# A change to a kernel

A Trainium2 kernel in Tile. Each change is traced through the code before it is run; then its result is given, and at the end why.

## The inputs

From the reference program:

~~~python
D_MODEL = 1024
BATCH = 1
SEQ = 256
DEPTH = 2
D_MIX = D_MODEL
S5_WIDTH = D_MIX // 2
S5_GROUP_CH = 16
S5_GROUPS = S5_WIDTH // S5_GROUP_CH
S5_STATE = 64
S5_CHUNK = 128
GLA_WIDTH = D_MIX - S5_WIDTH
GLA_HEADS = 4
GLA_DK = GLA_WIDTH // 2
GLA_HEAD_K = GLA_DK // GLA_HEADS
GLA_HEAD_V = GLA_WIDTH // GLA_HEADS
GLA_GATE_RANK = 16
GLA_GATE_TAU = 16.0
GLA_CHUNK = 64
IN_SPLITS = (S5_WIDTH, S5_WIDTH + GLA_DK, S5_WIDTH + 2 * GLA_DK, S5_WIDTH + 2 * GLA_DK + GLA_WIDTH, S5_WIDTH + 2 * GLA_DK + 2 * GLA_WIDTH)
IN_COLS = S5_WIDTH + 2 * GLA_DK + 2 * GLA_WIDTH + GLA_GATE_RANK
D_FF = 7 * D_MODEL // 2
N_EXPERTS = 8
TOP_K = 2
N_DENSE = (DEPTH + 1) // 2
N_MOE = DEPTH // 2
DN_ALPHA = (2.0 * DEPTH) ** 0.25
DN_BETA = (8.0 * DEPTH) ** -0.25
N_MOD = 6
MOD_STD = 0.1
LN_EPS = 1e-5
RMS_EPS = 1e-6
kernel_name = 'hymba_s5_gla_deepnorm_moe_trunk'
~~~

The reference program's inputs, by name, type and shape:

~~~text
x: float32 [1, 256, 1024]
c: float32 [1, 1024]
mod_w: float32 [2, 1024, 6144]
mod_b: float32 [2, 6144]
w_in: float32 [2, 1024, 2064]
w_out: float32 [2, 1024, 1024]
s5_lam_re: float32 [2, 32, 64]
s5_lam_im: float32 [2, 32, 64]
s5_log_dt: float32 [2, 32]
s5_b_re: float32 [2, 32, 64, 16]
s5_b_im: float32 [2, 32, 64, 16]
s5_c_re: float32 [2, 32, 16, 64]
s5_c_im: float32 [2, 32, 16, 64]
s5_d: float32 [2, 512]
s5_w_glu: float32 [2, 512, 512]
s5_b_glu: float32 [2, 512]
gla_w_alpha_up: float32 [2, 16, 256]
gla_b_alpha: float32 [2, 256]
gla_head_gain: float32 [2, 512]
ln_mix_g: float32 [2, 1024]
ln_mix_b: float32 [2, 1024]
ffn_w_gate: float32 [1, 1024, 3584]
ffn_w_up: float32 [1, 1024, 3584]
ffn_w_down: float32 [1, 3584, 1024]
moe_w_router: float32 [1, 1024, 8]
moe_b_router: float32 [1, 8]
moe_w_gate: float32 [1, 8, 1024, 3584]
moe_w_up: float32 [1, 8, 1024, 3584]
moe_w_down: float32 [1, 8, 3584, 1024]
ln_ffn_g: float32 [2, 1024]
ln_ffn_b: float32 [2, 1024]
~~~

## The kernel

This version passes the check below. Parts that the changes do not touch are left out, as marked.

~~~python
import math
from contextlib import ExitStack
import numpy as np
import concourse.bass as bass
import concourse.tile as tile
from concourse import mybir
from concourse._compat import with_exitstack
F32 = mybir.dt.float32
F32R = mybir.dt.float32r
I32 = mybir.dt.int32
AF = mybir.ActivationFunctionType
ALU = mybir.AluOpType
AX = mybir.AxisListType
PSUM = bass.MemoryType.PSUM
P = 128
T = 256
D = 1024
DFF = 3584
NE = 8
ALPHA = 4.0 ** 0.25
LN_EPS = 1e-5
RMS_EPS = 1e-6
LVL = (16, 8, 4, 2, 1, 0)
MAGIC = 1.5 * 2.0 ** 23
# ... lines 25 to 49 left out
    def __getitem__(self, i):
        if not isinstance(i, tuple):
            return list.__getitem__(self, i)
        s = i[1]
        o = s.start // 1024
        return list.__getitem__(self, o)[:, s.start - 1024 * o:s.stop - 1024 * o]
class Trunk:
    def __init__(self, ctx, tc, a):
        self.tc, self.nc, self.a = tc, tc.nc, a
        nc = tc.nc
        self.cst = ctx.enter_context(tc.tile_pool(name="cst", bufs=1))
        self.ring = ctx.enter_context(tc.tile_pool(name="ring", bufs=3))
        self.rings = [self.ring] * 3
        self.nraw = 0
        self.psum = ctx.enter_context(tc.tile_pool(name="psum", bufs=2, space=PSUM))
        self.dbg = a.get("dbg", {})
        cc = self.cst.tile([P, 848], F32, name="cc")
# ... lines 67 to 74 left out
        self.ones = self.cst.tile([P, P], F32, name="ones")
# ... lines 76 to 78 left out
    def bank(self, role):
        return self.psum.tile([P, 512], F32, name="bk" + role, tag="bk" + role)
    def mark(self, label):
        if "marks" in self.a:
            self.a["marks"].append((label, self.nc.get_next_instruction_name()))
    def debug(self, name, ap):
        if name in self.dbg:
            self.nc.sync.dma_start(self.dbg[name], ap)
    def slot(self):
        pool = self.rings[self.nraw % len(self.rings)]
        self.nraw += 1
        return pool.tile([P, 2048], F32, name="raw", tag="raw")
    def raw(self, src):
        t = self.slot()
        self.nc.sync.dma_start(t.rearrange("p (a b) -> p a b", a=src.shape[1]), src)
        return t
    def colunit(self, w, kh, c0, n=512):
        return w[512 * kh:512 * kh + 512, c0:c0 + n].rearrange("(k p) c -> p k c", p=P)
    def rowunit(self, w, r0):
        return w[r0:r0 + 256, :].rearrange("(k p) c -> p k c", p=P)
    def split(self, src, hi, lo):
        nc = self.nc
        nc.scalar.activation(hi, src, AF.Copy)
        nc.vector.tensor_tensor(lo, src, hi.bitcast(F32), op=ALU.subtract)
    def hilo(self, src):
        r = self.raw(src)
        wh, wl = Halves(), Halves()
        for h in range(2):
            wh.append(self.hlp.tile([P, 1024], F32R, name="wh", tag="wh", bufs=4))
            wl.append(self.hlp.tile([P, 1024], F32R, name="wl", tag="wl", bufs=4))
            self.split(r[:, 1024 * h:1024 * h + 1024], wh[h], wl[h])
        return wh, wl
    def load_cols(self, l):
        nc, a = self.nc, self.a
        q = nc.scalar if l == 0 else nc.gpsimd
        rows = self.tp.tile([P, P], F32, name=f"rows{l}", tag="rows")
        col = self.cst.tile([P, 98], F32, name=f"col{l}")
# ... lines 116 to 127 left out
    def init_mod(self):
        nc = self.nc
        cr = self.tp.tile([8, P], F32, name="c_rows")
# ... lines 131 to 134 left out
        ca = self.cst.tile([P, 8], F32, name="c_act")
        nc.scalar.activation(ca, ps[:, 0:8], AF.Silu)
        cz = self.cst.tile([P, 8, 32], F32, name="c_pad")
# ... lines 138 to 140 left out
        self.modc = {l: self.cst.tile([P, 4, 8], F32, name=f"modc{l}") for l in (0, 1)}
        yield
    def mod_units(self, l, which):
        return [self.raw(self.colunit(self.a["mod_w"][l], n % 2, 512 * (2 * which + n // 2))) for n in range(4)]
    def mod_pe(self, l, chunk, row, units):
        nc = self.nc
        ps = self.bank("m")
        for kh in range(2):
            u = units.pop(0) if units else self.raw(self.colunit(self.a["mod_w"][l], kh, 512 * chunk))
            for q in range(4):
                nc.tensor.matmul(ps[32 * q:32 * q + 32, :], self.c_pad[:, 4 * kh + q, :], u[:, 512 * q:512 * q + 512],
                                 start=(kh == 0), stop=(kh == 1), skip_group_check=True, tile_position=(0, 32 * q))
        nc.scalar.activation(row, ps, AF.Copy)
    def mod_dve(self, l, chunk, row, kh):
        nc = self.nc
        u = self.raw(self.colunit(self.a["mod_w"][l], kh, 512 * chunk))
        for q in range(4):
            k = 4 * kh + q
            src = u[:, 512 * q:512 * q + 512]
            if k == 0:
                nc.vector.tensor_scalar(row, src, self.c_act[:, 0:1], None, op0=ALU.mult)
            else:
                nc.vector.scalar_tensor_tensor(row, src, self.c_act[:, k:k + 1], row, op0=ALU.mult, op1=ALU.add)
    def mod(self, l, which, on_pe, units=None):
# ... lines 165 to 167 left out
        if gate:
            g = self.gtp.tile([P, D], F32, name=f"gt{l}{which}", tag="gt")
# ... lines 170 to 172 left out
        rows = [self.modp.tile([P, 512], F32, name="mrow", tag="mrow", bufs=2) for _ in range(2)]
# ... lines 174 to 200 left out
    def vexp(self, x, n, m1, tag):
        nc = self.nc
        V = lambda nm: self.tp.tile([P, n], F32, name=f"ve_{nm}{tag}")
# ... lines 204 to 213 left out
        e2 = self.tp.tile([P, n], I32, name=f"ve_e2{tag}")
# ... lines 215 to 224 left out
    def cmul(self, ore, oim, ar, ai, br, bi, t, eng=None):
        e = eng or self.nc.vector
        e.tensor_tensor(t[0], ar, br, op=ALU.mult)
        e.tensor_tensor(t[1], ai, bi, op=ALU.mult)
        e.tensor_tensor(t[2], ar, bi, op=ALU.mult)
        e.tensor_tensor(t[3], ai, br, op=ALU.mult)
        e.tensor_tensor(ore, t[0], t[1], op=ALU.subtract)
        e.tensor_tensor(oim, t[2], t[3], op=ALU.add)
    def s5_load(self, l):
# ... lines 234 to 236 left out
        rows = tp.tile([64, P], F32, name="s5rows")
# ... lines 238 to 241 left out
        ld = tp.tile([48, 2], F32, name="s5ld")
# ... lines 243 to 246 left out
        crow = tp.tile([P, 2, 4, 64], F32, name="s5crow", tag="s5crow")
# ... lines 248 to 250 left out
    def s5_tables(self, l):
        nc, a, tp = self.nc, self.a, self.tp
        V = nc.vector
# ... lines 254 to 259 left out
        par = tp.tile([P, 4, 16], F32, name="s5par")
# ... lines 261 to 265 left out
        bm = tp.tile([P, 2, 16, 16], F32, name="s5bm", tag="s5bm")
        nc.scalar.activation(bm, pb.rearrange("p (h a j) -> p a j h", h=16, a=2), AF.Copy)
        yield
        cm = tp.tile([P, 2, 16, 16], F32, name="s5cm")
# ... lines 270 to 275 left out
        N16 = lambda nm: tp.tile([P, 16], F32, name="s5_" + nm)
# ... lines 277 to 294 left out
        un = tp.tile([P, 2, 16], F32, name="s5un")
        pw = tp.tile([P, 2, 4, 16], F32, name="s5pw")
# ... lines 297 to 317 left out
        s4 = tp.tile([P, 4, 2, 16], F32, name="s5s4")
# ... lines 319 to 323 left out
        sc = [tp.tile([P, 16, 16], F32, name=f"s5sc{k}") for k in range(4)]
        bb = tp.tile([P, 2, 16, 16], F32, name="s5bb")
# ... lines 326 to 328 left out
        cp = self.tab.tile([P, 2, 16, 4, 32], F32, name="s5cp")
        c0 = tp.tile([P, 2, 16, 32], F32, name="s5c0", tag="s5bm")
        G = nc.gpsimd
        bps = [tp.tile([P, 8, 4, 32], F32, name=f"s5bp{n}") for n in range(2)]
# ... lines 333 to 336 left out
        gc = [tp.tile([P, 16, 16], F32, name=f"s5gc{k}") for k in range(4)]
# ... lines 338 to 341 left out
        nci = tp.tile([P, 16, 16], F32, name="s5nci")
# ... lines 343 to 354 left out
        bst = self.tab.tile([P, 16, 2, P], F32, name="s5bst")
        tri = self.tab.tile([P, 16, 4, 32], F32, name="s5tri")
# ... lines 357 to 391 left out
        e2, e4 = [tp.tile([P, 2, 16], F32, name=f"s5e{n}") for n in (2, 4)]
# ... lines 393 to 397 left out
        rot = self.tab.tile([P, 2, 16, 64], F32, name="s5rot")
# ... lines 399 to 401 left out
        e_4 = self.tab.tile([P, 16], F32, name="s5dec")
# ... lines 403 to 407 left out
        while n < 64:
# ... lines 409 to 418 left out
            if n < 64:
                nx = tp.tile([P, 2, 16], F32, name=f"s5st{n}")
# ... lines 421 to 431 left out
        dg = tp.tile([P, 16, 32], F32, name="s5dg", tag="s5crow")
# ... lines 433 to 438 left out
    def s5_state(self, l, uS):
        nc, wk, V = self.nc, self.wk, self.nc.vector
        t = self.s5
        xr = wk.tile([P, 16, 64], F32, name="s5xr")
        xi = wk.tile([P, 16, 64], F32, name="s5xi")
# ... lines 444 to 447 left out
        for g in range(4):
# ... lines 449 to 455 left out
            sn_ = wk.tile([P, 512], F32, name="s5sn", tag=("glkq", "s5sn")[g // 2], bufs=2)
# ... lines 457 to 460 left out
        for g in range(4):
# ... lines 462 to 471 left out
            tab, tde = [wk.tile([P, 2, 4, 64], F32, name="s5" + n, tag="s5" + n, bufs=1) for n in ("tab", "tde")]
# ... lines 473 to 480 left out
            dq = wk.tile([P, 4, 64], F32, name="s5dq", tag="s5dq", bufs=1)
# ... lines 482 to 484 left out
            vv = wk.tile([P, 2, 4, 64], F32, name="s5vv", tag="s5vv", bufs=1)
# ... lines 486 to 495 left out
    def s5_out(self, l, uS, xr, xi):
# ... lines 497 to 499 left out
        yg = wk.tile([P, 4, T], F32, name="s5yg")
# ... lines 501 to 513 left out
        for i2 in range(2):
            yn = wk.tile([P, 4, 4, 32], F32, name="s5yn", tag="s5tab", bufs=1)
# ... lines 516 to 533 left out
        for i in range(4):
            sg = wk.tile([P, T], F32, name="s5sg", tag=("s5tde", "s5vv")[i % 2], bufs=1)
            nc.scalar.activation(sg, pz[i // 2][:, 256 * (i % 2):256 * (i % 2) + 256], AF.Sigmoid,
                                 bias=self.cols["b_glu", l][:, i:i + 1])
            V.tensor_tensor(sg, yg[:, i, :], sg, op=ALU.mult)
            self.split(sg, self.hh[:, i, :], self.hl[:, i, :])
    def gla_run(self, l, q8, kT, aT, vn, gps):
        self.mark(f"gla{l}")
        nc, wk, V = self.nc, self.wk, self.nc.vector
        wa = wk.tile([16, 256], F32, name="wa")
# ... lines 544 to 548 left out
        S = lambda nm, tag=None, bufs=None: wk.tile([P, 512], F32, name=nm, tag=tag or nm, **({"bufs": bufs} if bufs else {}))
# ... lines 550 to 568 left out
        el = wk.tile([P, 8], F32, name="glel")
# ... lines 570 to 590 left out
        def block32(pb, n, kk, qq):
            for bk in range(8):
                tt, b4 = bk // 4, bk % 4
                for h in range(4):
                    pr, pa = h // 2, h % 2
                    r = slice(64 * pa, 64 * pa + 64)
                    o = 128 * (n % 3) + 64 * pr + 32 * tt
                    nc.tensor.matmul(pb[pa][32 * b4:32 * b4 + 32, o:o + 32], kk[r, pr, 32 * bk:32 * bk + 32],
                                     qq[r, pr, 32 * bk:32 * bk + 32], start=True, stop=True,
                                     tile_position=(64 * pa, 32 * b4))
        rds = []
        for g in range(2):
# ... lines 603 to 615 left out
            for n in range(3 * g, 3 * g + 3):
                kk, qq = level(LVL[n])
                block32(pb, n, kk, qq)
                if n == 5:
                    A = [wk.tile([P, 4, P], F32, name=f"glA{tt}", tag="s5sn", bufs=2) for tt in range(2)]
# ... lines 621 to 623 left out
                if n == 3 * g + 2:
                    for pa in range(2):
                        tm = wk.tile([P, 3, 4, 32], F32, name="gltm", bufs=1)
                        V.tensor_tensor(tm, pb[pa][:, 0:384].rearrange("p (l x i) -> p l x i", l=3, x=4),
                                        self.lmask[:, 3 * g:3 * g + 3, None, :].to_broadcast([P, 3, 4, 32]), op=ALU.mult)
                        rd = wk.tile([P, 2, 2, 32], F32, name=f"glrd{pa}{g}")
# ... lines 630 to 655 left out
        kn = wk.tile([P, 2, 256], F32, name="glkn", tag="s5xi")
        nc.scalar.activation(kn, pk.rearrange("p (t k) -> p t k", t=2), AF.Copy)
        st = wk.tile([P, 3, 2, P], F32, name="glst", tag="s5xr")
# ... lines 659 to 681 left out
        for tt in range(2):
# ... lines 683 to 701 left out
            ms = wk.tile([P, 4], F32, name="glms", tag="glms")
# ... lines 703 to 711 left out
        for tt in range(2):
# ... lines 713 to 715 left out
            xs = slice(128 * tt, 128 * tt + 128)
            self.split(pt.rearrange("p (k t) -> p k t", k=4), self.hh[:, 4:8, xs], self.hl[:, 4:8, xs])
        yield
    def rsqrt(self, x, n, tag):
        nc, V = self.nc, self.nc.vector
        y = self.sm.tile([P, n], F32, name=f"rq_y{tag}", tag=f"rq_y{tag}")
        t = self.sm.tile([P, n], F32, name=f"rq_t{tag}", tag=f"rq_t{tag}")
        V.tensor_scalar(y.bitcast(I32), x.bitcast(I32), -0.5, float(0x5f3759df), op0=ALU.mult, op1=ALU.add)
        for _ in range(3):
            V.tensor_tensor(t, y, y, op=ALU.mult)
            V.scalar_tensor_tensor(t, t, -0.5, x, op0=ALU.mult, op1=ALU.mult)
            V.scalar_tensor_tensor(y, t, 1.5, y, op0=ALU.add, op1=ALU.mult)
        return y
    def mixer(self, l, fill=()):
# ... lines 730 to 750 left out
        uS = wk.tile([P, 16, 64], F32, name="uS")
        uv = uS.rearrange("p (i q) c -> p i q c", q=4)
        def ustack(c, ps):
            if c % 2 == 0:
                return
            both = ubank[c // 2].rearrange("p (c t) -> p c t", c=2)
            for s in range(4):
                for q in range(4):
                    r = slice(32 * (3 - s), 32 * (3 - s) + 32)
                    dst, src = uv[r, c - 1:c + 1, q, :], both[32 * q:32 * q + 32, :, s::4]
                    if c == 1:
                        nc.scalar.activation(dst, src, AF.Copy)
                    else:
                        V.tensor_copy(dst, src)
        q8 = wk.tile([P, 2, T], F32, name="q8")
        kT = wk.tile([P, 2, T], F32, name="kT")
# ... lines 767 to 780 left out
        def qk(c, ps):
            if c < 2:
                nc.scalar.activation(q8[:, c, :], ps, AF.Copy, scale=0.125)
            else:
                nc.scalar.activation(kT[:, c - 2, :], ps, AF.Copy)
        wa = wk.tile([P, 8, 16], F32, name="wlow")
        nc.sync.dma_start(wa, w[:, 2048:2064].rearrange("(k p) c -> p k c", p=P))
        wah, wal = [wk.tile([P, 128], F32R, name=f"wlow{n}") for n in "hl"]
        self.split(wa.rearrange("p k c -> p (k c)"), wah, wal)
        stat(None, 512, 0, ustack)
        self.mark(f"win{l}q")
# ... lines 792 to 794 left out
        aT = wk.tile([16, T], F32, name="aT")
        vn = wk.tile([P, 2, 512], F32, name="vn")
        gps = wk.tile([P, 2, 512], F32, name="gn")
# ... lines 798 to 837 left out
    def norm_rows(self, l, gname, bname):
        g = self.lnp.tile([P, D], F32, name="lng", tag="lng")
        b = self.lnp.tile([P, D], F32, name="lnb", tag="lnb")
        self.nc.sync.dma_start(g, self.a[gname][l:l + 1, :].to_broadcast([P, D]))
        self.nc.sync.dma_start(b, self.a[bname][l:l + 1, :].to_broadcast([P, D]))
        return g, b
    def norm(self, l, ys, which, gb, mod=None, emit=None, hT=None):
# ... lines 845 to 848 left out
        if mod is not None:
# ... lines 850 to 852 left out
            cg = self.sm.tile([P, 8], F32, name="lncg", tag="lncg")
            cb = self.sm.tile([P, 8], F32, name="lncb", tag="lncb")
# ... lines 855 to 857 left out
        ts = ys if mod is None else [self.lnp.tile([P, D], F32, name=f"lnt{tt}") for tt in range(2)]
        mv = self.sm.tile([P, 2, 2], F32, name="lnmv", tag="lnmv")
        ve = self.sm.tile([P, 2], F32, name="lnve", tag="lnve")
        nb = self.sm.tile([P, 2], F32, name="lnnb", tag="lnnb")
        for tt in range(2):
            x, t = self.x[:, tt, :], ts[tt]
            st = self.sm.tile([P, 2, 6], F32, name="lnst", tag="lnst")
# ... lines 865 to 897 left out
    def h_block(self, ts, cg, cb, hT):
        nc, V = self.nc, self.nc.vector
        for k2 in range(4):
# ... lines 901 to 905 left out
            if hT is None:
                o = self.lnp.tile([P, 2, T], F32, name="htmp", tag="htmp", bufs=self.nht)
# ... lines 908 to 916 left out
            if hT is None:
                s = slice(2 * k2, 2 * k2 + 2)
                self.split(o, self.hh[:, s, :], self.hl[:, s, :])
    def ffn(self, i, extra):
        self.mark("ffn")
# ... lines 922 to 925 left out
        def hilo(src):
            r = self.hilo(src)
            next(extra, None)
            return r
# ... lines 930 to 943 left out
        def down(t, hf, mh, ml):
            wh, wl = hilo(self.rowunit(wd, 512 * t + 256 * hf))
            for f2 in range(2):
                for tt in range(2):
                    xs = slice(128 * tt, 128 * tt + 128)
                    for n, (mm, ww) in enumerate(((mh, wh), (mh, wl), (ml, wh))):
                        for h in range(2):
                            s = slice(1024 * f2 + 512 * h, 1024 * f2 + 512 * h + 512)
                            nc.tensor.matmul(ys[tt][h], mm[hf][:, f2, xs], ww[:, s],
                                             start=(t == 0 and hf == 0 and f2 == 0 and n == 0),
                                             stop=(t == 6 and hf == 1 and f2 == 1 and n == 2))
        prev = None
        for t in range(8):
            if t < 7:
                g = proj(wg, t)
                sg = self.fp.tile([P, 4, T], F32, name="sg", tag="sg", bufs=1)
# ... lines 960 to 967 left out
            if t < 7:
                mh, ml = [[self.fp.tile([P, 2, T], F32R, name=f"m{n}{hf}", tag=f"m{n}{hf}", bufs=1) for hf in range(2)] for n in "hl"]
# ... lines 970 to 972 left out
                for hf in range(2):
                    self.split(sg[:, 2 * hf:2 * hf + 2, :], mh[hf], ml[hf])
                prev = (mh, ml)
        for _ in extra:
            pass
        return ys
    def route(self, i):
# ... lines 980 to 982 left out
        wr = mp.tile([P, 8, NE], F32, name="wr")
        nc.gpsimd.dma_start(wr, a["moe_w_router"][i].rearrange("(k p) e -> p k e", p=P))
        br = mp.tile([P, NE], F32, name="br")
        nc.gpsimd.dma_start(br, a["moe_b_router"][i:i + 1, :].to_broadcast([P, NE]))
        B3 = [P, 2, NE]
        t3 = lambda nm: mp.tile(B3, F32, name="rt_" + nm)
        s1 = lambda nm: mp.tile([P, 2], F32, name="rt_" + nm)
        wp = mp.tile([P, 8, 32], F32, name="wrp")
        nc.gpsimd.memset(wp, 0.0)
        nc.gpsimd.tensor_copy(wp[:, :, 0:NE], wr)
        pt = self.bank("m")
        for k in range(8):
            q = k % 4
            nc.tensor.matmul(pt[32 * q:32 * q + 32, 0:T], wp[:, k, :], self.hT[:, k, :], start=(k < 4), stop=(k >= 4),
                             skip_group_check=True, tile_position=(0, 32 * q))
        lt = mp.tile([P, T], F32, name="rt_lt")
        nc.scalar.activation(lt, pt[:, 0:T], AF.Copy)
        lg = t3("lg")
        ps = self.bank("m")
        for tt in range(2):
            nc.tensor.matmul(ps[:, 8 * tt:8 * tt + 8], lt[:, 128 * tt:128 * tt + 128], self.sel8, start=(tt == 0), stop=True,
                             skip_group_check=True)
        V.tensor_tensor(lg, ps[:, 0:16].rearrange("p (t e) -> p t e", t=2), br[:, None, :].to_broadcast(B3), op=ALU.add)
        bc = lambda x: x[:, :, None].to_broadcast(B3)
        rev = self.rev8[:, None, :].to_broadcast(B3)
        def first_max(v, tag):
            m, sel, pk, oh = s1("m" + tag), t3("s" + tag), s1("p" + tag), t3("o" + tag)
            V.tensor_reduce(m, v, axis=AX.X, op=ALU.max)
            V.tensor_tensor(sel, v, bc(m), op=ALU.is_equal)
            V.tensor_tensor(sel, sel, rev, op=ALU.mult)
            V.tensor_reduce(pk, sel, axis=AX.X, op=ALU.max)
            V.tensor_tensor(oh, rev, bc(pk), op=ALU.is_equal)
            return m, oh
        m1, o1 = first_max(lg, "1")
        l2 = t3("l2")
        V.tensor_scalar(l2, o1, -1.0, 1.0, op0=ALU.mult, op1=ALU.add)
        V.tensor_tensor(l2, l2, lg, op=ALU.mult)
        V.scalar_tensor_tensor(l2, o1, -3.0e38, l2, op0=ALU.mult, op1=ALU.add)
        m2, o2 = first_max(l2, "2")
        w1, w2 = s1("w1"), s1("w2")
        V.tensor_tensor(w2, m2, m1, op=ALU.subtract)
        nc.scalar.activation(w2, w2, AF.Exp)
        V.tensor_scalar(w1, w2, 1.0, None, op0=ALU.add)
        V.reciprocal(w1, w1)
        V.tensor_tensor(w2, w2, w1, op=ALU.mult)
        wc, mk = t3("wc"), t3("mk")
        V.tensor_tensor(mk, o1, o2, op=ALU.add)
        V.tensor_tensor(o1, o1, bc(w1), op=ALU.mult)
        V.tensor_tensor(o2, o2, bc(w2), op=ALU.mult)
        V.tensor_tensor(wc, o1, o2, op=ALU.add)
        pr = self.bank("m")
        nc.tensor.matmul(pr[:, 0:8], self.tri, mk[:, 0, :], start=True, stop=False, skip_group_check=True)
        nc.tensor.matmul(pr[:, 8:16], self.tri, mk[:, 1, :], start=False, stop=False, skip_group_check=True)
        nc.tensor.matmul(pr[:, 8:16], self.ones, mk[:, 0, :], start=False, stop=False, skip_group_check=True)
        nc.tensor.matmul(pr[:, 16:24], self.ones, mk[:, 0, :], start=False, stop=False, skip_group_check=True)
        nc.tensor.matmul(pr[:, 16:24], self.ones, mk[:, 1, :], start=False, stop=True, skip_group_check=True)
        pos = t3("pos")
        V.scalar_tensor_tensor(pos, pr[:, 0:16].rearrange("p (t e) -> p t e", t=2), 1.0, mk, op0=ALU.add, op1=ALU.mult)
        V.tensor_scalar(pos, pos, -1.0, None, op0=ALU.add)
        mx = mp.tile([P, 1], F32, name="rt_mx")
        V.tensor_reduce(mx, pr[:, 16:24], axis=AX.X, op=ALU.max)
        over = mp.tile([P, 1], I32, name="rt_over")
        V.tensor_scalar(over, mx, 128.0, None, op0=ALU.is_gt)
        return pos, wc, over
    def onehot(self, pos, oh, first):
        V = self.nc.vector
        for tt in range(2):
            if first:
                V.tensor_scalar(oh[:, tt, :], self.iota, float(first), pos[:, tt, :], op0=ALU.add, op1=ALU.is_equal)
            else:
                V.tensor_scalar(oh[:, tt, :], self.iota, pos[:, tt, :], None, op0=ALU.is_equal)
    def slots(self, oh, wc):
        nc = self.nc
        ps = self.bank("m")
        for tt in range(2):
            nc.tensor.transpose(ps[:, 128 * tt:128 * tt + 128], oh[:, tt, :], self.ident)
        for tt in range(2):
            nc.tensor.matmul(ps[:, 256:257], oh[:, tt, :], wc[:, tt, :], start=(tt == 0), stop=(tt == 1), skip_group_check=True)
        return ps
    def moe_weights(self, i):
        a = self.a
        def sources():
            prev = None
            for e in range(NE):
                for t in range(7):
                    for w in (a["moe_w_gate"][i, e], a["moe_w_up"][i, e]):
                        for kh in range(2):
                            yield self.colunit(w, kh, 512 * t)
                    if prev is not None:
                        yield from down(*prev)
                    prev = (e, t)
            yield from down(*prev)
        def down(e, t):
            for hf in range(2):
                yield self.rowunit(a["moe_w_down"][i, e], 512 * t + 256 * hf)
        def parts():
            for src in sources():
                r = self.raw(src)
                for h in range(2):
                    wh = self.hlp.tile([P, 1024], F32R, name="wh", tag="wh", bufs=4)
                    wl = self.hlp.tile([P, 1024], F32R, name="wl", tag="wl", bufs=4)
                    self.split(r[:, 1024 * h:1024 * h + 1024], wh, wl)
                    yield wh, wl
        self.wgen, self.wq = parts(), []
    def moe_ahead(self, n=1):
        for _ in range(n):
            self.wq += [w for w in [next(self.wgen, None)] if w]
    def moe(self, l, i, routed):
        self.mark("moe")
        nc, V, a, mp = self.nc, self.nc.vector, self.a, self.mp
        sh, sc = self.modc[l][:, 2, :], self.modc[l][:, 3, :]
        pos, wc, over = routed
        acc = [mp.tile([P, D], F32, name=f"acc{tt}") for tt in range(2)]
        gt = self.gt[l, 5]
        mst = ExitStack()
        mw = mst.enter_context(self.tc.tile_pool(name="mw", bufs=1, side="right"))
        xhs = self.hlp.tile([P, 8, T], F32R, name="xh", tag="xh2", bufs=1)
        xls = self.hlp.tile([P, 8, T], F32R, name="xl", tag="xl2", bufs=1)
        side = []
        def step():
            if side and next(side[0], side) is side:
                side.pop(0)
                step()
        def part(mm):
            mm(*self.wq.pop(0))
            self.moe_ahead()
            step()
        G = {}
        def gather(e):
            oh = mw.tile([P, 2, 2, P], F32R, name="oh")
            for j in range(2):
                self.onehot(pos[:, :, e + j:e + j + 1], oh[:, :, j, :], 0)
            for _ in range(3):
                yield
            for j in range(2):
                ps = self.slots(oh[:, :, j, :].bitcast(F32), wc[:, :, e + j:e + j + 1])
                oT = mw.tile([P, T], F32R, name="oT", tag="oT", bufs=4)
                ws = mw.tile([P, 1], F32, name="ws", tag="ws", bufs=4)
                G[e + j] = [x[:, :, 128 * j:128 * j + 128] for x in (xhs, xls)] + [oT, ws]
                yield
                nc.scalar.activation(oT, ps[:, 0:256], AF.Copy)
                nc.scalar.activation(ws, ps[:, 256:257], AF.Copy)
            xg = mw.tile([P, 8, 2, P], F32, name="xg")
            G["xg"] = xg
            for k2 in range(4):
                pg = self.bank("m")
                for kk in range(2):
                    k = 2 * k2 + kk
                    for n, xx in enumerate(self.xs):
                        for tt in range(2):
                            nc.tensor.matmul(pg[:, 256 * kk:256 * kk + 256], xx[:, tt, 128 * k:128 * k + 128],
                                             oh[:, tt].rearrange("p j s -> p (j s)"),
                                             start=(kk == 0 and n == 0 and tt == 0), stop=(n == 1 and tt == 1), skip_group_check=True)
                yield
                for kk in range(2):
                    k = 2 * k2 + kk
                    o, d = pg[:, 256 * kk:256 * kk + 256], xg[:, k].rearrange("p j s -> p (j s)")
                    if k2 % 2:
                        V.tensor_scalar(d, o, sc[:, k:k + 1], sh[:, k:k + 1], op0=ALU.mult, op1=ALU.add)
                    else:
                        nc.scalar.activation(d, o, AF.Identity, bias=sh[:, k:k + 1], scale=sc[:, k:k + 1])
                yield
            xsplit(e)
        def xsplit(e):
            self.split(G["xg"][:, :, e % 2, :], *G[e][0:2])
        def proj(xh, xl):
            ps = self.bank("g")
            for k2 in range(4):
                def mm(wh, wl):
                    for k in range(2):
                        s = slice(512 * k, 512 * k + 512)
                        for n, (xx, ww) in enumerate(((xh, wh), (xh, wl), (xl, wh))):
                            nc.tensor.matmul(ps, xx[:, 2 * k2 + k, :], ww[:, s], start=(k2 == 0 and k == 0 and n == 0),
                                             stop=(k2 == 3 and k == 1 and n == 2))
                yield mm
            yield ps
        def turn(m, mhl):
            pt = self.bank("m")
            for f in range(4):
                nc.tensor.transpose(pt[:, 128 * f:128 * f + 128], m[:, 128 * f:128 * f + 128], self.ident)
            yield
            self.split(pt, *mhl)
            yield
        def down(t, mhl, y):
            mh, ml = mhl
            for f in range(4):
                def mm(wh, wl):
                    for n, (mm, ww) in enumerate(((mh, wh), (mh, wl), (ml, wh))):
                        for h in range(2):
                            nc.tensor.matmul(y[h], mm[:, 128 * f:128 * f + 128], ww[:, 512 * h:512 * h + 512],
                                             start=(t == 0 and f == 0 and n == 0), stop=(t == 6 and f == 3 and n == 2))
                part(mm)
        def scatter(e, y):
            _, _, oT, ws = G[e]
            yp = self.gtp.tile([P, D], F32, name="yp", tag="gt")
            yh, yl = [[mw.tile([P, 512], F32R, name=nm, tag=nm) for _ in range(2)] for nm in ("yh", "yl")]
            for h in range(2):
                s = slice(512 * h, 512 * h + 512)
                V.scalar_tensor_tensor(yp[:, s], y[h], ws, gt[:, s], op0=ALU.mult, op1=ALU.mult)
                yield
            for h in range(2):
                s = slice(512 * h, 512 * h + 512)
                self.split(yp[:, s], yh[h], yl[h])
                for tt in range(2):
                    yield
                    ps = self.bank("m")
                    nc.tensor.matmul(ps, oT[:, 128 * tt:128 * tt + 128], yh[h], start=True, stop=False)
                    nc.tensor.matmul(ps, oT[:, 128 * tt:128 * tt + 128], yl[h], start=False, stop=True)
                    yield
                    o = acc[tt][:, s]
                    if e == 0:
                        V.scalar_tensor_tensor(o, self.x[:, tt, s], ALPHA, ps, op0=ALU.mult, op1=ALU.add)
                    else:
                        V.tensor_tensor(o, o, ps, op=ALU.add)
        def both(xh, xl):
            r = []
            for _ in range(2):
                for v in proj(xh, xl):
                    if callable(v):
                        part(v)
                r.append(v)
                yield v
        with self.tc.manual_schedule(engines={nc.vector.engine, nc.tensor.engine}):
            for _ in gather(0):
                pass
            xsplit(1)
            prev = None
            for e in range(NE):
                for t in range(7):
                    if t == 0 and e and e % 2 == 0:
                        xsplit(e + 1)
                    xh, xl, _, _ = G[e]
                    gu = both(xh, xl)
                    g = next(gu)
                    m = self.modp.tile([P, 512], F32, name="m", tag="mrow", bufs=2)
                    nc.scalar.activation(m, g, AF.Silu)
                    u = next(gu)
                    V.tensor_tensor(m, m, u, op=ALU.mult)
                    mhl = [mw.tile([P, 512], F32R, name=f"m{n}", tag=f"m{n}", bufs=2) for n in "hl"]
                    if prev is not None:
                        down(*prev)
                        if t == 0:
                            side.append(scatter(e - 1, prev[2]))
                    side.insert(0, turn(m, mhl))
                    if t == 0:
                        y = [self.bank("ws"[e % 2]) for _ in range(2)]
                    if t == 3 and e % 2 and e + 1 < NE:
                        side.append(gather(e + 1))
                    prev = (t, mhl, y)
            while side:
                step()
            down(*prev)
            for _ in scatter(NE - 1, y):
                pass
        mst.close()
        self.moe_overflow(l, i, pos, wc, over, acc)
        return acc
    def moe_overflow(self, l, i, pos, wc, over, acc):
        self.mark("ovf")
        nc, V, a, tc = self.nc, self.nc.vector, self.a, self.tc
        sh, sc = self.modc[l][:, 2, :], self.modc[l][:, 3, :]
        gt = self.gt[l, 5]
        from concourse.bass import ds
        wg = a["moe_w_gate"][i].rearrange("e a b -> (e a) b")
        wu = a["moe_w_up"][i].rearrange("e a b -> (e a) b")
        wd = a["moe_w_down"][i].rearrange("e a b -> (e a) b")
        ov = nc.values_load(over[0:1, 0:1], min_val=0, max_val=1)
        with tc.If(ov > 0):
            with tc.tile_pool(name="ovf", bufs=1, side="right") as op:
                cp, cw = op.tile([P, 2, NE], F32, name="ocp"), op.tile([P, 2, NE], F32, name="ocw")
                V.tensor_copy(cp, pos)
                V.tensor_copy(cw, wc)
                with tc.For_i(0, NE, 1) as ei:
                    oh = op.tile([P, 2, P], F32, name="ooh")
                    self.onehot(cp[:, :, 0:1], oh, 128)
                    ps = self.slots(oh, cw[:, :, 0:1])
                    oT = op.tile([P, T], F32, name="ooT")
                    ws = op.tile([P, 1], F32, name="ows")
                    V.tensor_copy(oT, ps[:, 0:256])
                    V.tensor_copy(ws, ps[:, 256:257])
                    xg = op.tile([P, 8, P], F32, name="oxg")
                    for k4 in range(2):
                        pg = self.bank("m")
                        for kk in range(4):
                            k = 4 * k4 + kk
                            for tt in range(2):
                                nc.tensor.matmul(pg[:, 128 * kk:128 * kk + 128], self.x[:, tt, 128 * k:128 * k + 128], oh[:, tt, :],
                                                 start=(kk == 0 and tt == 0), stop=(tt == 1), skip_group_check=True)
                        for kk in range(4):
                            k = 4 * k4 + kk
                            V.tensor_scalar(xg[:, k, :], pg[:, 128 * kk:128 * kk + 128], sc[:, k:k + 1], sh[:, k:k + 1],
                                            op0=ALU.mult, op1=ALU.add)
                    y = [self.bank("w") for _ in range(2)]
                    for t in range(7):
                        gu = []
                        for w in (wg, wu):
                            p = self.bank("g")
                            for kh in range(2):
                                r = op.tile([P, 2048], F32, name="oraw", tag="oraw", bufs=2)
                                nc.sync.dma_start(r.rearrange("p (k c) -> p k c", k=4),
                                                  w[ds(ei * D + 512 * kh, 512), 512 * t:512 * t + 512].rearrange("(k p) c -> p k c", p=P))
                                for k4 in range(4):
                                    k = 4 * kh + k4
                                    nc.tensor.matmul(p, xg[:, k, :], r[:, 512 * k4:512 * k4 + 512], start=(k == 0), stop=(k == 7))
                            gu.append(p)
                        m = op.tile([P, 512], F32, name="om", tag="om")
                        nc.scalar.activation(m, gu[0], AF.Silu)
                        V.tensor_tensor(m, m, gu[1], op=ALU.mult)
                        pt = self.bank("m")
                        for f in range(4):
                            nc.tensor.transpose(pt[:, 128 * f:128 * f + 128], m[:, 128 * f:128 * f + 128], self.ident)
                        mT = op.tile([P, 512], F32, name="omT")
                        V.tensor_copy(mT, pt)
                        for hf in range(2):
                            r = op.tile([P, 2048], F32, name="oraw", tag="oraw", bufs=2)
                            nc.sync.dma_start(r.rearrange("p (k c) -> p k c", k=2),
                                              wd[ds(ei * DFF + 512 * t + 256 * hf, 256), :].rearrange("(k p) c -> p k c", p=P))
                            for f2 in range(2):
                                f = 2 * hf + f2
                                for h in range(2):
                                    nc.tensor.matmul(y[h], mT[:, 128 * f:128 * f + 128],
                                                     r[:, 1024 * f2 + 512 * h:1024 * f2 + 512 * h + 512],
                                                     start=(t == 0 and f == 0), stop=(t == 6 and f == 3))
                    for h in range(2):
                        yw = op.tile([P, 512], F32, name="oyw", tag="om")
                        V.scalar_tensor_tensor(yw, y[h], ws, gt[:, 512 * h:512 * h + 512], op0=ALU.mult, op1=ALU.mult)
                        for tt in range(2):
                            ps = self.bank("m")
                            nc.tensor.matmul(ps, oT[:, 128 * tt:128 * tt + 128], yw, start=True, stop=True)
                            o = acc[tt][:, 512 * h:512 * h + 512]
                            V.tensor_tensor(o, o, ps, op=ALU.add)
                    for cur in (cp, cw):
                        for e in range(NE - 1):
                            V.tensor_copy(cur[:, :, e:e + 1], cur[:, :, e + 1:e + 2])
@with_exitstack
def trunk(ctx: ExitStack, tc: tile.TileContext, a, out):
    nc = tc.nc
    K = Trunk(ctx, tc, a)
    def pool(st, name, bufs=1, side="right"):
        return st.enter_context(tc.tile_pool(name=name, bufs=bufs, side=side, reuse_waits="tile"))
    K.gtp = pool(ctx, "gtp", 2, "left")
    K.modp = pool(ctx, "modp", 2, "left")
    K.sm = pool(ctx, "sm", 2, "left")
    K.x = K.cst.tile([P, 2, D], F32, name="x")
    run = lambda *gens: [None for g in gens for _ in g]
    lay = ExitStack()
    K.hlp = pool(ctx, "hlp", 2, "left")
    def h_tiles():
        K.hh = K.hlp.tile([P, 8, T], F32R, name="hh", tag="xh2", bufs=1)
        K.hl = K.hlp.tile([P, 8, T], F32R, name="hl", tag="xl2", bufs=1)
    K.tab = pool(lay, "tab0")
    K.wka = pool(lay, "wka0")
    with ExitStack() as st:
        K.tp = pool(st, "tp0")
        ringa = pool(st, "ringa", 2)
        K.rings = [K.ring] * 3 + [ringa] * 2
        K.lnp, K.nht = K.tp, 1
        im, lc = K.init_mod(), K.load_cols(0)
        next(im)
        K.s5_load(0)
        u0 = K.mod_units(0, 0)
        next(lc)
        nc.scalar.dma_start(K.x, a["x"][0].rearrange("(t p) d -> p t d", p=P))
        run(im)
        ta = K.s5_tables(0)
        for _ in range(2):
            next(ta)
        m0 = K.mod(0, 0, True, u0)
        next(m0), next(m0)
        run(lc, m0, K.mod(0, 1, True))
        h_tiles()
        K.mark("h0")
        for v in ta:
            if v == "late":
                break
        K.h_block([K.x[:, tt, :] for tt in range(2)], K.modc[0][:, 1, :], K.modc[0][:, 0, :], None)
        mix = K.mixer(0, [K.mod(0, w, True) for w in (2, 3, 4)])
        next(mix)
        K.mark("s5tabb0")
        run(ta)
        K.rings = [K.ring] * 3
        K.nht = 2
    for l in range(2):
        if l:
            K.wka = pool(lay, "wka1")
            mix = K.mixer(1, [K.mod(1, 5, True)])
            next(mix)
        K.wk = pool(lay, f"wk{l}")
        run(mix)
        lay.close()
        nxt = ExitStack()
        if l == 0:
            K.tab = pool(nxt, "tab1")
            st = ExitStack()
            ringb = pool(st, "ringb", 2)
            K.rings = [K.ring] * 3 + [ringb] * 2
        else:
            st = ExitStack()
            K.mp = pool(st, "mp")
        ys = K.w_out(l)
        if l:
            ringb = pool(st, "ringc", 7)
            K.rings = [K.ring] * 3 + [ringb] * 7
            K.moe_weights(0)
            K.moe_ahead(2)
        with ExitStack() as st2:
            K.lnp = pool(st2, f"lnp{l}")
            h_tiles()
            K.hT = None if l == 0 else K.lnp.tile([P, 8, T], F32, name="hT")
            K.norm(l, ys, 2, K.norm_rows(l, "ln_mix_g", "ln_mix_b"), mod=(l, 2), hT=K.hT)
            if l:
                K.xs = [K.mp.tile([P, 2, D], F32R, name=f"x{n}") for n in "hl"]
                for tt in range(2):
                    K.split(K.x[:, tt, :], K.xs[0][:, tt, :], K.xs[1][:, tt, :])
                K.moe_ahead(2)
                routed = K.route(0)
# ... lines 1399 to 1406 left out
            def extras():
                lc = K.load_cols(1)
                next(lc)
                yield from K.mod(0, 5, True)
                yield from lc
                ta = K.s5_tables(1)
                for w in (0, 1, 2, 3, 4):
                    for _ in K.mod(1, w, w == 2):
                        yield
                        if next(ta, 0) is None:
                            yield
                yield from ta
# ... lines 1419 to 1438 left out
_INS = ['x', 'c', 'mod_w', 'mod_b', 'w_in', 'w_out', 's5_lam_re', 's5_lam_im', 's5_log_dt', 's5_b_re', 's5_b_im',
# ... lines 1440 to 1442 left out
def kernel(**inputs):
# ... lines 1444 to 1450 left out
    for name in _INS + ['cst']:
        arr = shape_constants() if name == 'cst' else _np.ascontiguousarray(inputs[name])
        arrays[f"in_{name}_dram"] = arr
        args[name] = nc.dram_tensor(f"in_{name}_dram", arr.shape, _mybir.dt.from_np(arr.dtype), kind="ExternalInput").ap()
    out = nc.dram_tensor("out_0_dram", (1, T, D), _mybir.dt.float32, kind="ExternalOutput").ap()
# ... lines 1456 to 1460 left out
~~~

## The check

Each version is built for the chip and then run in the instruction-level simulator with its race detector on. The run must end, and the outputs must be finite and agree with the reference within bounds. A version can fail by a data race, a semaphore race, a deadlock, NaN or inf, wrong values, a read of memory that it has not written, or a refusal by the build. The simulator fills memory that was never written with NaN and refuses most reads of bytes that still belong to an earlier tile. Tile gives a tile its slot at its first write; tiles of one tag take their slots in the order in which the code first writes them, while other ready work may be reordered; a deadlock over slots is found when the kernel is built.

## Change 1, to the kernel above

~~~diff
--- before.py
+++ after.py
@@ -1181,8 +1181,11 @@
                 V.scalar_tensor_tensor(yp[:, s], y[h], ws, gt[:, s], op0=ALU.mult, op1=ALU.mult)
                 yield
             for h in range(2):
+                self.split(yp[:, 512 * h:512 * h + 512], yh[h], yl[h])
+                yield
+            yield
+            for h in range(2):
                 s = slice(512 * h, 512 * h + 512)
-                self.split(yp[:, s], yh[h], yl[h])
                 for tt in range(2):
                     yield
                     ps = self.bank("m")
~~~

### Trace

1. The diff has one hunk, in `scatter`.
 - Added: a loop over h that calls `self.split` on each half of `yp` into `yh[h]`, `yl[h]`, with a `yield` per half, then one more `yield`.
 - Removed: the split at the head of the second h loop.
 - Touched: tags "yh" and "yl" of pool `mw`, tag "gt" (`yp`), bank "m" timing, and the step count of `side`. Shapes stay at [128, 512].

2. Operand legality. `split` does `nc.scalar.activation(hi, src, AF.Copy)` and `nc.vector.tensor_tensor(lo, src, hi.bitcast(F32), op=ALU.subtract)`. The operands are the SBUF tiles used before. Both halves of `yp` are written in the first loop, before either split. That closes.

3. Slots. `mw` is opened with `bufs=1`. The line `yh, yl = [[mw.tile([P, 512], F32R, name=nm, tag=nm) for _ in range(2)] for nm in ("yh", "yl")]` gives no `bufs`. So `yh[0]` and `yh[1]` share one slot, and `yl[0]` and `yl[1]` share another. Before the change, h=0's four matmuls stood ahead of the h=1 split. Now `yl[1]`'s first write, on Vector, stands ahead of every matmul that reads `yl[0]`, yet must wait for them all. Question: can TensorE reach those matmuls while Vector stands still?

4. Order. `manual_schedule(engines={nc.vector.engine, nc.tensor.engine})` names exactly the two engines involved, so each is taken in code order. The Trainium skill states that the Vector queue is strict FIFO and that matmuls start and complete in program order. TensorE may run ahead of Vector until a matmul needs a later Vector result.

5. Scatter steps by hand.
 - next 1, 2: `yp` halves.
 - next 3: split h=0.
 - next 4: split h=1.
 - next 5, 6: nothing.
 - next 7: tt=0 matmuls of h=0.
 - next 8: its `acc` operation.
 - next 9: tt=1 matmuls of h=0, the last readers of `yl[0]`.
 - next 10: its `acc` operation.
 - next 11 to 14: h=1.

6. Placement for the first trip, e=1. At t=0, `scatter(0, ...)` is appended and `turn` is inserted ahead of it. The earlier turn has drained, and gather is appended only at t=3. At t=1 there are 8 parts in `both` and 4 in `down`, 12 steps in all. Steps 1 and 2 are the turn: transposes, then split. At step 3 the turn ends and is popped, and the nested `step()` runs scatter next 1. So next k runs at part k+2: the `yl[1]` write is in part 6, the tt=0 matmuls in part 9, the tt=1 matmuls in part 11.

7. Bank "m" as a blocker. The sequence is turn's `pt`, tt=0, tt=1, with two banks. tt=1 takes `pt`'s bank, and `pt`'s last Vector read is at step 2, before `yl[1]`. No cycle here. `down` in parts 9 to 12 reads the turn's `mhl`, also split at step 2. That closes too.

8. Weights. `part` runs `mm(*self.wq.pop(0))`, then `self.moe_ahead()`, then `step()`. The printed priming is `moe_ahead(2)` twice, 4 entries, matching `bufs=4` of "wh" and "wl". Part n consumes entry n and then emits the split of entry n+4. Part 6 emits entry 10's split and then, in `step()`, the `yl[1]` write. Entry 11's `wl` subtract comes in part 7, behind `yl[1]` on Vector.

9. Part 11 on TensorE. Its down matmuls include `(mh, wl)` with entry 11's `wl`, and precede the tt=1 scatter matmuls. The cycle is:
 - Vector's `yl[1]` write waits for the tt=1 matmul that reads `yl[0]`.
 - That matmul is behind part 11's matmuls in TensorE order.
 - Those need entry 11's `wl`.
 - Its subtract is behind the `yl[1]` write in Vector order.
 The code breaks it nowhere. ScalarE is outside the manual order, but can only write `wh`; the subtract is on Vector. Lines 1399 to 1406 are left out; the printed priming gives 4.

10. Middle and last trips. For e=2 to 7 the t=1 trip has the same numbers: any gather appended at t=3 of an odd e is done by the next expert. The final `for _ in scatter(NE - 1, y)` has no parts between its steps, so TensorE gets through both tt matmuls on two "m" banks. It would not block, but comes after the first cycle.

11. Other suspicions. With the 3 extra yields, next 11 to 14 fall in t=2. Vector reads `y` at next 1 and 2, unmoved, and y banks alternate between "w" and "s". `yp` in tag "gt" is read by both splits earlier than before. The values written to `acc` would be unchanged, in the same order, so no wrong sum follows.

12. Weighing. The one fault is the cycle over the single "yl" slot, first met at e=1, t=1, and it does not depend on timing. Slot release is tracked, so a race or stale read is not the expected form. Forecast: the build finds a deadlock over slots.

Verdict before the run: it deadlocks (chance of passing: 4 in 100).

### Result

The version deadlocked.

~~~text
DeadlockException: Deadlock detected!
Tile raw_8624 (needed by I-8625, InstDMACopy from kernel.py::93) is waiting for a slot of tag 'raw' (without tag= or offset=, a tile's tag is its name) of pool 'ring' (bufs=3); all of that tag's slots are held by raw_8363, raw_8389, raw_8416.
Tile yh_8288 (needed by I-8330, InstActivation from kernel.py::101) is waiting for a slot of tag 'yh' (without tag= or offset=, a tile's tag is its name) of pool 'mw' (bufs=1); all of that tag's slots are held by yh_8287.
Tile raw_8599 (needed by I-8600, InstDMACopy from kernel.py::93) is waiting for a slot of tag 'raw' (without tag= or offset=, a tile's tag is its name) of pool 'ringc' (bufs=7); all of that tag's slots are held by raw_8338, raw_8445, raw_8474, raw_8500, raw_8525, raw_8547, raw_8570.
Tile wh_8391 (needed by I-8393, InstActivation from kernel.py::101) is waiting for a slot of tag 'wh' (without tag= or offset=, a tile's tag is its name) of pool 'hlp' (bufs=4); all of that tag's slots are held by wh_8340, wh_8350, wh_8365, wh_8378.
If the tiles on a line above must be live at the same time, raise bufs= for their tag or give some of them another tag.
  line 1459, in kernel: with _tile.TileContext(nc, schedule_with_timeline_sim=True) as tc:
~~~

## Trying a fix

Step 9 found this cycle: `yh_8288` waits on `yh_8287` in `mw` (bufs=1), the twin of the single "yl" slot; the `raw` and `wh` waits follow. Each tag needs two slots, 4 KiB more per partition; `ringc` (bufs=7) gives up one 8 KiB slot for them.

~~~diff
--- before.py
+++ after.py
@@ -1176,5 +1176,5 @@
             _, _, oT, ws = G[e]
             yp = self.gtp.tile([P, D], F32, name="yp", tag="gt")
-            yh, yl = [[mw.tile([P, 512], F32R, name=nm, tag=nm) for _ in range(2)] for nm in ("yh", "yl")]
+            yh, yl = [[mw.tile([P, 512], F32R, name=nm, tag=nm, bufs=2) for _ in range(2)] for nm in ("yh", "yl")]
             for h in range(2):
                 s = slice(512 * h, 512 * h + 512)
@@ -1385,6 +1385,6 @@
         ys = K.w_out(l)
         if l:
-            ringb = pool(st, "ringc", 7)
-            K.rings = [K.ring] * 3 + [ringb] * 7
+            ringb = pool(st, "ringc", 6)
+            K.rings = [K.ring] * 3 + [ringb] * 6
             K.moe_weights(0)
             K.moe_ahead(2)
~~~

With two slots per tag, the h=1 split waits only for the previous scatter's readers, which finished long before. The printed pools add up to almost 208 KiB, so 4 KiB more alone would likely not fit; removing one 8 KiB `raw` slot leaves a net 4 KiB gain. Raw tiles are split in the order they are loaded, so nine slots should bring no cycle. The risk left is a left-out line that relies on seven. Chance of passing: 88 in 100.

The patched version passed the check.

The run confirms that two slots per "yh" and "yl", with `ringc` at six, pass; it was not run on a chip. The patch cures the fault for the check and keeps both hoisted splits and the extra `yield`. It gives up one of the `ringc` slots for weights loaded ahead. No run tested either hunk alone, so that 4 KiB more would not fit is an unproven estimate from printed tiles.

## Why change 1 failed

A tile of a tag with one slot can be written only after the last reader of the tile before it. That rule comes from the code and the message. Before the change, half 0's four matmuls stood ahead of half 1's split in code order, so `manual_schedule` let TensorE free the slot before Vector needed it. With two slots the hoisted split no longer waits for them.

On a chip. The build stops while the instructions are being ordered, so no program exists and nothing reaches a chip.

The trace in hindsight. The forecast of the trace was right. Steps 3, 6, 8 and 9 decided it. The four `wh` tiles held fit step 8's lead of four, which rested on printed priming with nearby lines left out, but do not prove it, since the tag has four slots in any case. Step 4 is false in "names exactly the two engines involved": three are, since `split` writes `hi` with `nc.scalar.activation`, and the stuck `yh` write is that ScalarE instruction. The trace followed `yl` alone, but `yl[1]`'s subtract also reads that `hi`, so the cycle is the same. Step 10's claim that the final `scatter` would not block on one slot per tag was not tested: the patched version has two. Step 11 is false in saying that `yp` is read by both splits earlier than before: half 0's split is at next 3 in both versions, and only half 1's moves, from next 7 to next 4. The verdict does not rest on it. The run of the patched version showed no second fault.

To carry over. When a split or other write is hoisted out of a loop over tiles of one tag, compare the number of tiles now live with `bufs`. If there are too few slots, check whether a reader that frees the slot needs an instruction queued after the blocked write, or stands, in fixed engine order, behind work that needs one. If slots are added, add up the space they take as well.
